# A change to a kernel

A Trainium2 kernel in raw Bass. Each change is traced through the code before it is run; then its result is given, and at the end why.

## The inputs

From the reference program:

~~~python
D_MODEL = 1024
BATCH = 1
SEQ = 512
DEPTH = 1
PLE_DIM = 256
D_MIX = D_MODEL
W_GRP = D_MIX // 4
N_HEADS_GRP = 4
HEAD_DIM = W_GRP // N_HEADS_GRP
GMLP_CHUNK = 128
RGLRU_CONV = 4
RGLRU_C = 8.0
HGRN_CHUNK = 64
POOL_WINDOWS = (2, 4, 8, 16)
D_FF = 2816
FFN_CONV = 3
EPS = 1e-6
COLS_A = 2 * W_GRP
COLS_B = 2 * W_GRP
COLS_C = 4 * W_GRP
COLS_D = W_GRP
OFF_B = COLS_A
OFF_C = OFF_B + COLS_B
OFF_D = OFF_C + COLS_C
D_PROJ = OFF_D + COLS_D
DEPTH_2 = 2
HEAD_DIM_2 = 64
ATTN_Q_HEADS = 8
ATTN_KV_HEADS = 2
ATTN_GROUP = ATTN_Q_HEADS // ATTN_KV_HEADS
ATTN_WIDTH = ATTN_Q_HEADS * HEAD_DIM_2
ATTN_KV_WIDTH = ATTN_KV_HEADS * HEAD_DIM_2
WINDOW = 128
ATTN_BLOCK = 128
RWKV_HEADS = 8
RWKV_WIDTH = RWKV_HEADS * HEAD_DIM_2
DECAY_LORA = 64
ICLR_LORA = 64
GATE_LORA = 128
RWKV_SIZES = (RWKV_WIDTH, RWKV_WIDTH, RWKV_WIDTH, DECAY_LORA, ICLR_LORA, GATE_LORA)
RWKV_COLS = sum(RWKV_SIZES)
RWKV_LN_EPS = 64e-5
RET_HEADS = 8
RET_WIDTH = RET_HEADS * HEAD_DIM_2
RET_CHUNK = 128
def setup_inputs(seed=0):
    out = dict(first_inputs(seed))
    for name, value in second_inputs(seed + 1).items():
        if name != "x":
            out[name + "_2"] = value
    return out
def setup_inputs(seed=0):
    import zlib
    import numpy as np
    out = dict(_drawn_inputs(seed))
    spreads = {}
    factors = {'a_ln_g': 8.0,
     'a_ln_b': 7.787,
     'b_ba': 8.0,
     'b_bx': 8.0,
     'c_norm_g': 5.286,
     'norm2_g': 2.71,
     'norm3_g': 26.327,
     'attn_q_norm_g_2': 8.0,
     'attn_k_norm_g_2': 8.0,
     'attn_sinks_2': 147.906,
     'rwkv_w2_2': 8.0,
     'rwkv_a0_2': 3.614,
     'rwkv_k_k_2': 7.183,
     'rwkv_k_a_2': 5.912,
     'rwkv_lnx_g_2': 6.065,
     'rwkv_lnx_b_2': 5.984,
     'norm2_g_2': 2.706}
    for name, (base, spread) in spreads.items():
        noise = np.random.default_rng([zlib.crc32(name.encode()), seed]).standard_normal(out[name].shape)
        drawn = base * np.exp(spread * noise) if base else spread * noise
        out[name] = jnp.asarray(drawn.astype(out[name].dtype))
    for name, factor in factors.items():
        out[name] = (out[name] * factor).astype(out[name].dtype)
    return out
~~~

## The kernel

This version passes the check below. Parts that the changes do not touch are left out, as marked.

~~~python
from contextlib import ExitStack
import numpy as np
import concourse.bass as bass
from concourse import mybir
F32, F32R, U32 = mybir.dt.float32, mybir.dt.float32r, mybir.dt.uint32
ACT, ALU = mybir.ActivationFunctionType, mybir.AluOpType
AX = mybir.AxisListType
P = 128
T = 512
NT = T // P
D = 1024
DC = D // P
LAYERS = 2
HD = 64
CH = 64
FFC = 2816 // P
PARTS = (8, 8, 6)
EPS = 1e-6
LN_EPS = 64e-5
# ... lines 20 to 23 left out
RW_PAIRS, RET_PAIRS, AT_PAIRS = 7, 8, 3
LAYER_PAIRS = RW_PAIRS + RET_PAIRS + AT_PAIRS + O_PAIRS + X_OUT + FFN_PAIRS
G_N1, G_N2, G_N3, G_FIN, G_L = 0, 1, 2, 3, 4
V_MU, V_W0, V_A0, V_KK, V_KA, V_RK, V_LNG, V_LNB, V_GQ, V_GK, V_SINK = 0, 14, 18, 22, 26, 30, 34, 38, 42, 43, 44
# ... lines 28 to 30 left out
def shape_constants():
# ... lines 32 to 37 left out
    c["eps"] = np.tile(np.array([EPS, LN_EPS]), (P, 1))
# ... lines 39 to 78 left out
def build(nc, dram, out):
    ctx = ExitStack()
    with ctx:
        at = [16512]
        def place(name, shape, dt=F32, offset=None):
            n = 4 * int(np.prod(shape))
            if offset is None:
                offset = at[0]
                at[0] += (n + 31) // 32 * 32
            return nc.alloc_sbuf_tensor_at(name, [P, *shape], dt, offset=offset), offset
        x, _ = place("x", (DC, T))
        xg_hi, _ = place("xg_hi", (DC, T), F32R)
        xg_lo, _ = place("xg_lo", (DC, T), F32R)
        junk, _ = place("junk", (1,))
        raw, _ = place("raw", (2, DC * P))
        w_hi, _ = place("w_hi", (2, DC * P), F32R)
        w_lo, _ = place("w_lo", (2, DC * P), F32R)
        rstd, _ = place("rstd", (T,))
        sumsq, _ = place("sumsq", (T,))
        K = {}
        for name, shape in KEEP:
            K[name], _ = place(name, shape)
        base = at[0]
        for name, shape in FIRST:
            K[name], _ = place(name, shape, U32 if name == "hgmask" else F32)
        z, _ = place("z", (18, T))
        y_hi, _ = place("y_hi", (DC, T), F32R)
        y_lo, _ = place("y_lo", (DC, T), F32R)
        m1 = {}
        for name, shape in (("ta", (2, T)), ("tb", (2, T)), ("tc", (2, T)), ("td", (2, T + 16)), ("te", (2, T)), ("tf", (2, T)),
                            ("tg", (2, T)), ("th", (2, T))):
            m1[name], _ = place("m1_" + name, shape)
        att, _ = place("att", (2, 2, 4, P))
        sml, _ = place("sml", (64,))
        S1, _ = place("S1", (2, P))
        assert at[0] <= 229376, at[0]
        at[0] = base
        for name, shape in RWKV:
            K[name], _ = place(name, shape)
        end = at[0]
        at[0] = base
        for name, shape in RETAT:
            K[name], _ = place(name, shape)
        at[0] = max(end, at[0])
# ... lines 123 to 126 left out
        y1_hi, _ = place("y1_hi", (4, T), F32R, offset=rw_at)
        y1_lo, _ = place("y1_lo", (4, T), F32R, offset=rw_at + C4)
        z_at, _ = place("z_at", (6, T), offset=rw_at + 2 * C4)
        y2_hi, _ = place("y2_hi", (4, T), F32R, offset=rt_at)
        y2_lo, _ = place("y2_lo", (4, T), F32R, offset=rt_at + C4)
        hid_hi, _ = place("hid_hi", (DC, T), F32R, offset=rt_at)
        hid_lo, _ = place("hid_lo", (DC, T), F32R, offset=rt_at + 2 * C4)
        emb_at = base + 24 * 1024
        emb_hi, _ = place("emb_hi", (2, T), F32R, offset=emb_at)
        emb_lo, _ = place("emb_lo", (2, T), F32R, offset=emb_at + C4 // 2)
        emb, _ = place("emb", (2, T), F32, offset=emb_at + C4)
        assert emb_at + 3 * C4 // 2 <= rt_at and base + 4 * sum(int(np.prod(shape)) for _, shape in FIRST) <= emb_at
        rw = {}
        for name, shape in (("AR", (4, 2, P)), ("bon", (4, P)), ("sq", (4, P)), ("tokB", (T,)),
                            ("tokK", (T,)), ("tokV", (T,)), ("tokA", (T,)), ("W", (T,)), ("U", (T,)), ("S", (4, P)),
                            ("pc", (4, 2))):
            rw[name], _ = place("rw_" + name, shape)
        lo_at, hi_at = at[0], at[0] + 2 * C4
# ... lines 145 to 147 left out
        for k, name in enumerate(("G", "X", "Y", "TL")):
# ... lines 149 to 151 left out
        assert hi_at + 2 * C4 <= 229376, hi_at
        at[0] = scratch
        mixed, _ = place("mixed", (DC, T))
        ffn = {}
        for name in ("sq", "t", "act", "h"):
            ffn[name], _ = place("ffn_" + name, (T,))
        mixer = at[0]
        for name, shape in (("pad", (2, T + 2)), ("cv", (2, T))):
            ffn[name], _ = place("ffn_" + name, shape)
        rstd_fin, sumsq_fin = ffn["cv"][:, 0, :], ffn["cv"][:, 1, :]
        at[0] = mixer
        rt = {}
        for name, shape in (("t1", (4, P)), ("t2", (4, P)), ("qr", (4, P)), ("kr", (4, P)), ("qx", (4, P)),
# ... lines 165 to 178 stand in the diff
            return ctx.enter_context(nc.semaphore(name))
        raw_in = [sem(f"raw_in{s}") for s in range(2)]
        w_split = [sem(f"w_split{s}") for s in range(2)]
        hi_done = [sem(f"hi_done{s}") for s in range(2)]
        slot_done = [sem(f"slot_done{s}") for s in range(2)]
# ... lines 184 to 190 left out
        pool_turn, act_turn, pe_turn, dve_turn = sem("pool_turn"), sem("act_turn"), sem("pe_turn"), sem("dve_turn")
        s1 = {n: sem("b1_" + n) for n in (
            "z", "vT", "iev", "act1", "vn", "wm", "sv", "conv", "ri", "sig", "la", "ea", "mlt", "scan", "hx", "hl", "lf", "lv",
            "ex", "qk", "sc", "scev", "kh", "khT", "khv", "o", "kv", "st", "on", "os", "osq", "pool", "dwy", "sqr",
            "gel", "sil")}
        s2 = {n: sem("rw_" + n) for n in (
            "z", "lora_in", "lora", "pre", "sig", "kkr", "nrm_in", "nrm", "rn", "root", "L", "exp", "opk", "ops", "tr", "tok",
            "sc", "scev", "g1", "x", "xev", "tl", "y", "yi", "xg", "xgev", "w", "wev", "ah", "ahev", "u", "uev", "sread", "st", "stev", "yo",
            "ysb", "ysum", "yc", "ysq", "yvar", "yroot", "done")}
# ... lines 200 to 206 stand in the diff
            return ap.unsqueeze(2).to_broadcast([ap.shape[0], ap.shape[1], n])
        def mid(ap, n):
            return ap.unsqueeze(1).to_broadcast([ap.shape[0], n, ap.shape[1]])
        def r3(ap, k):
            return ap.rearrange("p (a b) -> p a b", a=k)
        def bits(ap):
            return ap.bitcast(F32)
        def tile_of(t, a, k, n):
            return t[:, a:a + k, bass.ts(n, P)]
        block = ctx.enter_context(nc.Block())
        @block.sync
        def _(sp):
            def load(pairs, names, I0, index=None, from_pair=0):
                def one(i):
                    for s in range(2):
                        src = dram[names[s]] if index is None else dram[names[s]][index]
                        n = src.shape[-1]
                        sp.wait_ge(w_split[s], I0 + i + 1)
                        sp.sem_inc(pe_turn, 1)
                        sp.dma_start(raw[:, s, 0:n], src[i + from_pair, s] if len(src.shape) == 4 else src[i + from_pair]).then_inc(raw_in[s], 16)
                with sp.Fori(0, pairs) as i:
# ... lines 228 to 243 left out
            with sp.Fori(0, LAYERS) as l:
                I = B1_PAIRS + l * LAYER_PAIRS
                sp.dma_start(K["vec2"][:], dram["vec2"][l]).then_inc(layer_in, 16)
                for name, _ in RWKV:
                    sp.dma_start(K[name][:], dram[name][l] if len(dram[name].shape) > 1 + len(dict(RWKV)[name]) else dram[name]).then_inc(layer_in, 16)
                for n, name in ((RW_PAIRS, "w2_rw"), (RET_PAIRS, "w2_ret"), (AT_PAIRS, "w2_at")):
                    load(n, (name, name), I, l); I = I + n
                sp.wait_ge(s2["done"], l * NT + NT)
                sp.sem_inc(pe_turn, 1)
# ... lines 253 to 264 left out
        def _(pool):
            for s in range(2):
                pool.sem_inc(w_split[s], 1)
            def split(pairs, widths, I0):
                with pool.Fori(0, pairs) as i:
                    for s in range(2):
# ... lines 271 to 278 left out
                        nc.gpsimd.tensor_tensor(w_lo[:, s, 0:n], raw[:, s, 0:n], bits(w_hi[:, s, 0:n]),
                                                ALU.subtract).then_inc(w_split[s], 1)
# ... lines 281 to 295 left out
        def _(pe):
# ... lines 297 to 301 left out
            def slot(s, I, a, chunks):
                hi, lo = a
                pe.wait_ge(w_split[s], I + 2)
                pe.wait_ge(acc_free[s], I + 1)
                pe.sem_inc(pe_turn, 1)
                n = len(chunks)
                for m, v in ((0, hi), (0, lo), (1, hi)):
                    w = (w_hi, w_lo)[m]
                    for k, c in enumerate(chunks):
                        last = mm(acc[s][:], w[:, s, k * P:(k + 1) * P], v[:, c, :], v is hi and m == 0 and k == 0, m == 1 and k == n - 1)
                    if v is lo:
                        last.then_inc(hi_done[s], 1)
                last.then_inc(slot_done[s], 1)
            def late(s, I, a, chunks, ready, count, order=None):
                pe.wait_ge(w_split[s], I + 2)
                pe.wait_ge(acc_free[s], I + 1)
                pe.sem_inc(pe_turn, 1)
                n = len(chunks)
                for i, k in enumerate(order or range(n)):
                    w, c = slice(k * P, (k + 1) * P), chunks[k]
                    pe.wait_ge(ready, count + i + 1)
                    pe.sem_inc(pe_turn, 1)
# ... lines 324 to 337 left out
            def slots(pairs, I0, a, chunks):
                with pe.Fori(0, pairs) as i:
                    for s in range(2):
                        slot(s, I0 + i, a, chunks)
            xg, hid, yy, em = (xg_hi, xg_lo), (hid_hi, hid_lo), (y_hi, y_lo), (emb_hi, emb_lo)
            y1, y2, four = (y1_hi, y1_lo), (y2_hi, y2_lo), range(4)
            full = range(DC)
            def stats(count):
                pe.wait_ge(sumsq_ready, count)
                pe.sem_inc(pe_turn, 1)
# ... lines 348 to 357 left out
            def head_sums(o, v):
                return mm(o, K["headones"][:], v, True, True)
# ... lines 360 to 366 left out
            def transposed(b, src):
# ... lines 368 to 371 left out
                last.then_inc(s1["vT"], 1)
# ... lines 373 to 401 left out
            count = 0
            for lev in range(8):
                pe.wait_ge(s1["qk"], lev + 1)
                for half in range(2):
                    if count >= 2:
                        pe.wait_ge(s1["scev"], count - 1)
# ... lines 408 to 417 left out
                    last.then_inc(s1["sc"], 1)
# ... lines 419 to 430 left out
            for n in range(NT):
# ... lines 432 to 447 left out
                last.then_inc(s1["kv"], 1)
# ... lines 449 to 463 left out
            with pe.Fori(0, LAYERS) as l:
# ... lines 465 to 467 left out
                pe.sem_inc(pe_turn, 1)
                pe.wait_ge(layer_in, load_wait * (1 + len(RWKV)) * (l + 1))
                pe.sem_inc(pe_turn, 1)
                with pe.Fori(0, NT) as n:
                    it, F = l * NT + n, I + 2 * n
                    def after(name, k, per=1):
                        pe.wait_ge(s2[name], it * per + k)
                        pe.sem_inc(pe_turn, 1)
# ... lines 476 to 484 left out
                    head_sums(bank[1][:], rw["bon"][:].rearrange("p a b -> p (a b)")).then_inc(s2["nrm"], 1)
# ... lines 486 to 492 left out
                            nc.tensor.transpose(bank[b][:, j * P:(j + 1) * P], rw[src][:, j, :], K["ident"][:])
# ... lines 494 to 496 left out
                    for h in range(8):
# ... lines 498 to 504 left out
                        mm(b[:, 2 * P:4 * P], rw["KT"][r, j, :], ar, True, True).then_inc(s2["sc"], 1)
# ... lines 506 to 512 left out
                    for lev in range(1, 6):
# ... lines 514 to 522 left out
                        for half in range(2):
# ... lines 524 to 529 left out
                            last.then_inc(s2["xg"], 1)
# ... lines 531 to 539 left out
                    for c in range(2):
# ... lines 541 to 559 left out
                        for j in range(4):
                            js = slice(j * P, (j + 1) * P)
# ... lines 562 to 565 left out
                        j, p = h // 2, h % 2
                        o = bank[0][p * HD:(p + 1) * HD, j * P:(j + 1) * P]
                        last = mm(o, rw["U"][:, h * HD:(h + 1) * HD], rw["SC"][:, h, 1, :], False, h == 7, True)
                    last.then_inc(s2["yo"], 1)
                    after("ysb", 1)
                    head_sums(r3(bank[2][:], 4), tile_of(z_rw, 4, 4, n)).then_inc(s2["ysum"], 1)
# ... lines 572 to 578 stand in the diff
                pe.sem_inc(pe_turn, 1)
                with pe.Fori(0, NT) as n:
                    it, F = l * NT + n, I + 2 * n
                    def after(name, k, per=1):
                        pe.wait_ge(s3[name], it * per + k)
                        pe.sem_inc(pe_turn, 1)
                    pe.wait_ge(s3["z"], l + 1)
                    after("rev", 1, 2)
                    mm(bank[0][:], K["swap"][:], tile_of(z_rt, 0, 4, n), True, True)
                    mm(bank[1][:], K["swap"][:], tile_of(z_rt, 4, 4, n), True, True).then_inc(s3["sw"], 1)
                    after("vf", 1)
                    for j in range(4):
                        last = nc.tensor.transpose(bank[5][:, j * P:(j + 1) * P], rt["o"][:, j, :], K["ident"][:])
                    last.then_inc(s3["vT"], 1)
                    slot(0, F, xg, full)
                    after("rot", 1)
                    for p in range(2):
                        r = slice(p * HD, (p + 1) * HD)
                        for j in range(4):
                            mm(bank[2 + p][:, j * P:(j + 1) * P], rt["kr"][r, j, :], rt["qr"][r, j, :], True, True)
                    for j in range(4):
                        last = nc.tensor.transpose(bank[4][:, j * P:(j + 1) * P], rt["kr"][:, j, :], K["ident"][:])
                    last.then_inc(s3["sc"], 1)
                    slot(1, F, y1, four)
                    after("kz", 1)
                    after("vt", 1)
                    for j in range(4):
                        js = slice(j * P, (j + 1) * P)
# ... lines 607 to 611 left out
                    for j in range(4):
                        js = slice(j * P, (j + 1) * P)
                        last = mm(bank[1][:, js], rt["kz"][:, js], rt["vt"][:, js], True, True)
                    last.then_inc(s3["o"], 1)
                    after("osb", 1)
                    head_sums(bank[5][:], rt["sq"][:].rearrange("p a b -> p (a b)")).then_inc(s3["osum"], 1)
# ... lines 618 to 623 stand in the diff
                    it, F = l * NT + n, I + 2 * n
# ... lines 625 to 652 stand in the diff
                        j, p = h // 2, h % 2
# ... lines 654 to 660 stand in the diff
                pe.sem_inc(pe_turn, 1)
                with pe.Fori(0, DC) as j:
                    slot(0, I + j, xg, full)
                    slot(1, I + j, y1, four)
                I = I + DC
                hid0 = FFC + l * (DC + FFC)
# ... lines 667 to 669 left out
        def _(dve):
# ... lines 671 to 673 left out
            def tt(o, a, b, op=ALU.mult):
                return v.tensor_tensor(o, a, b, op)
            def done(s, I):
                dve.wait_ge(slot_done[s], I + 2)
            def splitted(hi, lo, src):
                v.tensor_copy(hi, src)
                dve.drain()
                return tt(lo, src, bits(hi), ALU.subtract)
            def norm_chunk(j, gain):
                v.tensor_scalar(ffn["t"][:], x[:, j, :], gain, None, ALU.mult)
                tt(ffn["sq"][:], x[:, j, :], x[:, j, :])
# ... lines 685 to 688 left out
                tt(xg_lo[:, j, :], ffn["t"][:], bits(xg_hi[:, j, :]), ALU.subtract).then_inc(xg_ready, 1)
# ... lines 690 to 696 left out
            def add_to_x(I0, gain=None, final=False):
# ... lines 698 to 700 left out
                with dve.Fori(0, X_OUT) as i:
                    for s in range(2):
                        j = 2 * i + s
                        done(s, I0 + i)
                        tt(x[:, j, :], x[:, j, :], acc[s][:], ALU.add).then_inc(acc_free[s], 1)
# ... lines 706 to 717 left out
            def swiglu(I, pre0, gain):
                for k, n in enumerate(PARTS):
                    with dve.Fori(0, n) as i:
# ... lines 721 to 723 left out
                        scaled(1, I + i, ffn["sq"][:]).then_inc(acc_free[1], 1)
# ... lines 725 to 732 left out
            def ms(ap, val=0.0):
                return v.memset(ap, val)
# ... lines 735 to 887 left out
            def chosen(lev):
                for half in range(2):
                    dve.wait_ge(s1["sc"], 2 * lev + half + 1)
# ... lines 891 to 895 left out
            for lev in range(7):
# ... lines 897 to 903 left out
                if lev == 1:
                    dve.wait_ge(s1["vT"], 2)
                decayed(lev)
                dve.sem_inc(s1["qk"], 1)
                if lev > 0:
                    chosen(lev - 1)
            dve.sem_inc(s1["qk"], 1)
# ... lines 911 to 958 left out
            for n in range(NT):
                dve.wait_ge(s1["kv"], n + 1)
# ... lines 961 to 1069 left out
            vec2 = K["vec2"]
            def pcol(k, n=4):
                return vec2[:, k:k + n]
            with dve.Fori(0, LAYERS) as l:
# ... lines 1074 to 1097 left out
                def after(name, it, k, per=1):
                    dve.wait_ge(s2[name], it * per + k)
                def say(name, k=1):
                    dve.drain()
                    dve.sem_inc(s2[name], k)
# ... lines 1103 to 1118 left out
                def rwkv_tile(n, before):
                    it, F = l * NT + n, I + 2 * n
                    def take(s, k):
                        scaled(s, F + k, z_rt[:, bass.ds(4 * n + 2 * k + s, 1), :].rearrange("p a b -> p (a b)")).then_inc(acc_free[s], 1)
# ... lines 1123 to 1152 left out
                    v.tensor_scalar(rw["sq"][:], r3(bank[0][:], 4), 1e-24, None, ALU.max)
# ... lines 1154 to 1188 left out
                    for lev in range(1, 6):
# ... lines 1190 to 1193 left out
                        for half in range(2):
                            after("y", it, 2 * (lev - 1) + half + 1, 10)
                            tt(rw["Y"][:, 4 * half:4 * half + 4], r3(bank[3 + half][:], 4), mid(K["ident"][:], 4), ALU.add)
                            say("yi")
                    if before is not None:
                        gated(before)
                    for c in range(2):
                        after("sread", it, c + 1, 2)
                        tt(rw["S"][:], rw["S"][:], bc(rw["pc"][:, :, c], P))
                        dve.drain()
                        after("st", it, c + 1, 2)
                        for p in range(2):
                            r = slice(p * HD, (p + 1) * HD)
                            tt(rw["S"][r, :, r], rw["S"][r, :, r], r3(bank[1][r, :], 4)[:, :, r], ALU.add)
                        say("stev")
                    after("yo", it, 1)
                    dve.sem_inc(dve_turn, 1)
                    v.tensor_copy(zk, r3(bank[0][:], 4))
                    say("ysb")
                    after("ysum", it, 1)
                    v.scalar_tensor_tensor(zk, r3(bank[2][:], 4), -1.0 / HD, zk, ALU.mult, ALU.add)
                    dve.drain()
                    tt(r3(rw["U"][:], 4), zk, zk)
                    say("ysq")
                rwkv_tile(0, None)
                with dve.Fori(1, NT) as n:
                    rwkv_tile(n, n - 1)
                normalised(NT - 1)
# ... lines 1222 to 1230 stand in the diff
                    dve.drain()
                    dve.sem_inc(o_gate, 1)
                def branch(i, first, dst):
                    dve.wait_ge(o_sig, l * O_PAIRS + i + 1)
                    done(1, first + i)
                    tt(dst, acc[1][:], ffn["act"][:]).then_inc(acc_free[1], 1)
                    dve.drain()
                O = I
                dve.wait_ge(retat_in, load_wait * len(RETAT) * (l + 1))
                ms(rt["R"][:])
                dve.drain()
                dve.sem_inc(s3["z"], 1)
                with dve.Fori(0, NT) as n:
                    it = l * NT + n
                    def after(name, k, per=1):
                        dve.wait_ge(s3[name], it * per + k)
                    def say(name, k=1):
                        dve.drain()
                        dve.sem_inc(s3[name], k)
                    say("rev")
                    cosn, sinn = (mid(K[k][:, bass.ts(n, P)], 4) for k in ("cos", "sin"))
                    for a, dst in ((0, "qr"), (4, "kr")):
                        tt(rt["t1"][:], tile_of(z_rt, a, 4, n), cosn)
# ... lines 1254 to 1261 left out
                    gate(2 * n, O)
                    after("sc", 1)
                    for p in range(2):
                        tt(rt["ST"][:, p], r3(bank[2 + p][:], 4), K["dmat"][:, p])
                    tt(r3(rt["kz"][:], 8), r3(bank[4][:], 8), bc(K["zeta"][:], HD))
                    say("kz")
                    branch(2 * n, O, mixed[:, 2 * n, :])
                    after("o", 1)
                    v.tensor_copy(rt["o"][:], r3(bank[0][:], 4))
                    dve.drain()
                    tt(rt["sq"][:], rt["o"][:], rt["o"][:])
                    say("osb")
                    tt(rt["R"][:], rt["R"][:], bc(K["cdecay"][:], P))
                    dve.drain()
                    for p in range(2):
                        r = slice(p * HD, (p + 1) * HD)
                        tt(rt["R"][r, :, r], rt["R"][r, :, r], r3(bank[1][r, :], 4)[:, :, r], ALU.add)
                    say("rev")
                    after("root", 1)
                    tt(rt["o"][:], rt["o"][:], rt["sq"][:])
                    dve.drain()
                    after("silu", 1)
                    tt(rt["o"][:], rt["o"][:], rt["gs"][:])
                    dve.drain()
                    splitted(tile_of(y2_hi, 0, 4, n), tile_of(y2_lo, 0, 4, n), rt["o"][:])
# ... lines 1287 to 1296 stand in the diff
                        dve.wait_ge(s4[name], it * per + k)
                    def add_branch(k):
                        j = 2 * n + k
                        branch(DC + j, O, ffn["sq"][:])
                        tt(mixed[:, j, :], mixed[:, j, :], ffn["sq"][:], ALU.add)
                        dve.drain()
# ... lines 1303 to 1348 stand in the diff
                    v.tensor_copy(an["o"][:], r3(bank[4][:], 4))
                    dve.drain()
                    splitted(tile_of(y1_hi, 0, 4, n), tile_of(y1_lo, 0, 4, n), an["o"][:])
                    say("done")
                with dve.Fori(0, DC) as j:
                    gate(2 * DC + j, O)
                    branch(2 * DC + j, O, ffn["h"][:])
                    tt(ffn["h"][:], ffn["h"][:], mixed[:, j, :], ALU.add)
# ... lines 1357 to 1363 left out
                ms(rstd_fin, 1.0)
# ... lines 1365 to 1367 left out
        def _(act):
            def fn(o, i, f, **kw):
                return nc.scalar.activation(o, i, f, **kw)
            def rsqrt(o, sums, n, eps=None):
                if eps is None:
                    fn(o, sums, ACT.Ln)
                else:
                    fn(o, sums, ACT.Ln, scale=1.0 / n, bias=K["eps"][:, eps:eps + 1])
                act.drain()
                return fn(o, o, ACT.Exp, scale=-0.5)
            def log_table():
                fn(junk[:], K["eps"][:, 0:1], ACT.Ln)
            def roots(count):
                act.wait_ge(stat_ready, count)
                act.sem_inc(act_turn, 1)
                rsqrt(rstd[:], bank[5][:], D, 0).then_inc(root_ready, 1)
            def gates(n, pre0, f, src="t"):
                with act.Fori(0, n) as i:
                    act.wait_ge(h_pre, pre0 + i + 1)
                    act.sem_inc(act_turn, 1)
# ... lines 1388 to 1397 left out
            fn(lp[2], lp[1], ACT.Exp).then_inc(s1["ea"], 1)
# ... lines 1399 to 1406 left out
            act.wait_ge(s1["vT"], 1)
# ... lines 1408 to 1419 left out
            fn(inv, inv, ACT.Exp, scale=-1.0).then_inc(s1["scan"], 1)
            act.wait_ge(s1["lv"], 1)
            ag = sml[:, 48:56].rearrange("p (n c) -> p n c", n=NT)
            rsqrt(sml[:, 0:4], ag[:, :, 1], 1, 0).then_inc(s1["sqr"], 1)
            act.wait_ge(s1["hx"], 1)
            fn(m1["tb"][:], m1["tb"][:], ACT.Sqrt, scale=2.0).then_inc(s1["hl"], 1)
# ... lines 1426 to 1429 left out
            fn(m1["tf"][:], m1["tf"][:], ACT.Ln, bias=1.0).then_inc(s1["sil"], 1)
            act.wait_ge(s1["z"], 6)
            fn(z[:, 6:8, :], z[:, 6:8, :], ACT.Silu)
            act.wait_ge(s1["vT"], 2)
# ... lines 1434 to 1438 left out
            for lev in range(7):
                act.wait_ge(s1["ex"], lev + 1)
                e = m1[("ta", "tf")[lev % 2]]
                fn(e[:], e[:], ACT.Exp).then_inc(s1["hl"], 1)
            act.wait_ge(s1["ex"], 8)
            fn(m1["tf"][:], m1["td"][:, :, 0:T], ACT.Exp)
            fn(m1["ta"][:], m1["ta"][:], ACT.Exp).then_inc(s1["hl"], 1)
# ... lines 1446 to 1454 left out
            with act.Fori(0, LAYERS) as l:
                roots(2 * l + 5)
                act.wait_ge(s2["z"], l + 1)
                act.sem_inc(act_turn, 1)
                fn(z_rw[0:HD, 12, :], z_rw[0:HD, 12, :], ACT.Tanh)
                fn(z_rw[:, 13, :], z_rw[:, 13, :], ACT.Sigmoid).then_inc(s2["lora_in"], 1)
                with act.Fori(0, NT) as n:
                    it = l * NT + n
                    def after(name, k, per=1):
                        act.wait_ge(s2[name], it * per + k)
                        act.sem_inc(act_turn, 1)
# ... lines 1466 to 1472 left out
                    fn(rw["Dl"][:], rw["Dl"][:], ACT.Exp, scale=-DECAY).then_inc(s2["exp"], 1)
                    log_table()
                    after("rn", 1)
                    rsqrt(rw["sq"][:], rw["sq"][:], 1).then_inc(s2["root"], 1)
                    after("tr", 1)
                    fn(rw["tokB"][:], bank[0][:], ACT.Copy)
                    fn(rw["tokK"][:], bank[1][:], ACT.Copy)
                    fn(rw["tokV"][:], bank[2][:], ACT.Copy)
                    fn(rw["tokA"][:], bank[5][:], ACT.Copy).then_inc(s2["tok"], 1)
                    for half in range(2):
                        after("x", half + 1, 2)
                        fn(rw["X"][:, 4 * half:4 * half + 4], r3(bank[half][:], 4), ACT.Copy).then_inc(s2["xev"], 1)
                    for lev in range(1, 6):
                        for half in range(2):
                            after("xg", 2 * (lev - 1) + half + 1, 10)
                            if lev < 5:
                                fn(rw["X"][:, 4 * half:4 * half + 4], r3(bank[half][:], 4), ACT.Copy)
                            fn(rw["G"][:, 4 * half:4 * half + 4], r3(bank[(2, 5)[half]][:], 4), ACT.Copy).then_inc(s2["xgev"], 1)
                    after("w", 1)
                    fn(rw["W"][:], bank[3][:], ACT.Copy).then_inc(s2["wev"], 1)
                    after("ah", 1)
                    fn(rw["bon"][:], r3(bank[5][:], 4), ACT.Copy).then_inc(s2["ahev"], 1)
                    for c in range(2):
                        cs = slice(c * CH, (c + 1) * CH)
                        after("u", c + 1, 2)
                        fn(rw["U"][cs, :], bank[(4, 3)[c]][cs, :], ACT.Copy).then_inc(s2["uev"], 1)
                    log_table()
                    after("yvar", 1)
                    rsqrt(rw["U"][:], bank[5][:], HD, 1).then_inc(s2["yroot"], 1)
                def gate_sigmoid(i):
# ... lines 1503 to 1508 stand in the diff
                    it = l * NT + n
                    def after(name, k, per=1):
                        act.wait_ge(s3[name], it * per + k)
                        act.sem_inc(act_turn, 1)
                    after("rev", 1, 2)
                    fn(rt["o"][:], tile_of(z_rt, 12, 4, n), ACT.Copy).then_inc(s3["vf"], 1)
                    fn(rt["gs"][:], tile_of(z_rt, 8, 4, n), ACT.Silu).then_inc(s3["silu"], 1)
                    after("vT", 1)
                    fn(rt["vt"][:], bank[5][:], ACT.Copy).then_inc(s3["vt"], 1)
                    gate_sigmoid(2 * n)
# ... lines 1519 to 1549 stand in the diff
                roots(2 * l + 6)
                gates(FFC, FFC + PE_PAIRS + l * FFC, ACT.Silu)
def slots(w, order=None):
    k, n = w.shape[0] // P, w.shape[1] // P
    s = w.reshape(k, P, n, P).transpose(2, 1, 0, 3)
    if order is not None:
        s = s[np.asarray(order)]
    return np.ascontiguousarray(s).reshape(-1, 2, P, k * P)
# ... lines 1558 to 1561 left out
def block_diagonal(w):
    o = np.zeros((P, 2, P), w.dtype)
    for h in range(4):
        p = slice((h % 2) * HD, (h % 2 + 1) * HD)
        o[p, h // 2, p] = w[h]
    return o
def lay_out(a):
# ... lines 1569 to 1580 left out
    def ffn(name, up, down):
        pairs, at = slots(up, both), 0
# ... lines 1583 to 1602 left out
    for l in range(LAYERS):
# ... lines 1604 to 1614 left out
        gate, up = slots(w["w_ffn_gate"]).reshape(FFC, P, DC * P), slots(w["w_ffn_up"]).reshape(FFC, P, DC * P)
        pairs, at = np.stack([gate, up], 1), 0
# ... lines 1617 to 1643 left out
~~~

## The check

Each version is built for the chip and then run in the instruction-level simulator with its race detector on. The run must end, and the outputs must be finite and agree with the reference within bounds. A version can fail by a data race, a semaphore race, a deadlock, NaN or inf, wrong values, a read of memory that it has not written, or a refusal by the build. The simulator fills memory that was never written with NaN and refuses most reads of bytes that still belong to an earlier tile. The race detector takes semaphore waits and drains, with what follows from them, as order. Queue order serves between TensorE's matmuls and transposes, except in the row-tile case below; on another engine it does not order a compute instruction's write after an earlier compute instruction's read, whatever the distance. It also counts as data races, when nothing orders them, two engines on one PSUM bank and 32-partition quadrant, reads included; two matmuls from different row tiles of one tiling mode into one bank and quadrant; and two Pool instructions in which different Q7 cores both read or both write the same 16 partitions, the cores being counted from each operand's start partition. A wait on an engine's compute instruction covers its earlier compute instructions. Most reads of SBUF or PSUM bytes last written under another tensor's name are refused, padding included.

## Change 1, to the kernel above

~~~diff
--- before.py
+++ after.py
@@ -165,14 +165,19 @@
                             ("kz", (T,)), ("vt", (T,)), ("R", (4, P)), ("o", (4, P)), ("ST", (2, 4, P)), ("sq", (4, P)),
                             ("gs", (4, P))):
             rt[name], _ = place("rt_" + name, shape)
+        end_rt = at[0]
+        at[0] = mixer
+        an = {}
+        for name, shape in (("q", (4, P)), ("kw", (2, 2 * P)), ("v", (2, P)), ("s", (2, 4, 2 * P)), ("pT", (8, 2, P)), ("o", (4, P)), ("mx", (8,)),
+                            ("nm", (8,)), ("sum", (8,)), ("es", (8,))):
+            an[name], _ = place("an_" + name, shape)
+        at[0] = max(end_rt, at[0])
+        an["k"], _ = place("an_k", (2, P + T))
         assert at[0] <= 229376, at[0]
         at[0] = mixer
-        an = {}
-        for name, shape in (("sq", (5, P)), ("rs", (5, P)), ("q", (4, P)), ("k", (2, 2, P)), ("v", (2, P)), ("vf", (P,)),
-                            ("s", (2, 4, 2 * P)), ("pT", (8, 2, P)), ("o", (4, P)), ("mx", (8,)), ("nm", (8,)),
-                            ("sum", (8,)), ("es", (8,))):
-            an[name], _ = place("an_" + name, shape)
-        assert at[0] <= 229376, at[0]
+        an["rs"], _ = place("an_rs", (4, T))
+        an["sq"], _ = place("an_sq", (5, T))
+        assert at[0] <= end_rt, at[0]
         acc = [ctx.enter_context(nc.psum_tensor(f"acc{s}", [P, T], F32)) for s in range(2)]
         bank = [ctx.enter_context(nc.psum_tensor(f"bank{s}", [P, T], F32)) for s in range(6)]
         def sem(name):
@@ -200,7 +205,7 @@
         s3 = {n: sem("rt_" + n) for n in (
             "z", "sw", "vf", "vT", "rot", "sc", "st", "ktr", "kz", "vt", "o", "rev", "osb", "osum", "root", "silu", "done")}
         s4 = {n: sem("an_" + n) for n in (
-            "z", "vT", "sq", "ss", "root", "qk", "sc", "s", "mx", "p", "pn", "pT", "pTe", "o", "done", "dup")}
+            "sq", "ss", "root", "kn", "dup", "qc", "sc", "mx", "p", "pn", "pT", "pTe", "o", "done")}
         o_gate, o_sig = sem("o_gate"), sem("o_sig")
         load_wait = 16
         def bc(ap, n):
@@ -572,7 +577,24 @@
                     after("ysq", 1)
                     head_sums(bank[5][:], rw["U"][:]).then_inc(s2["yvar"], 1)
                 I = I + RET_PAIRS
-                slots(AT_PAIRS, I, xg, full); I = I + AT_PAIRS
+                for i in range(AT_PAIRS):
+                    for s in range(2):
+                        slot(s, I + i, xg, full)
+                    if i > 0:
+                        pe.wait_ge(s4["sq"], AT_PAIRS * l + i)
+                        pe.sem_inc(pe_turn, 1)
+                        for c in range(2 * i - 2, 2 * i):
+                            last = head_sums(bank[c][:], an["sq"][:, c, :])
+                        last.then_inc(s4["ss"], 1)
+                I = I + AT_PAIRS
+                pe.wait_ge(s4["sq"], AT_PAIRS * l + AT_PAIRS)
+                pe.sem_inc(pe_turn, 1)
+                head_sums(bank[4][:], an["sq"][:, 4, :])
+                for n in range(NT):
+                    last = nc.tensor.transpose(bank[5][:, n * P:(n + 1) * P], z_at[:, 5, n * P:(n + 1) * P], K["ident"][:])
+                last.then_inc(s4["ss"], 1)
+                pe.wait_ge(s4["root"], AT_PAIRS * l + AT_PAIRS)
+                pe.sem_inc(pe_turn, 1)
                 pe.wait_ge(s2["done"], l * NT + NT)
                 pe.sem_inc(pe_turn, 1)
                 pe.wait_ge(retat_in, load_wait * len(RETAT) * (l + 1))
@@ -618,6 +640,8 @@
                     slot(0, F + 1, xg, full)
                     slot(1, F + 1, y1, four)
                 I = I + 2 * NT
+                pe.wait_ge(s4["dup"], l + 1)
+                pe.sem_inc(pe_turn, 1)
                 pe.wait_ge(s3["done"], l * NT + NT)
                 pe.sem_inc(pe_turn, 1)
                 with pe.Fori(0, NT) as n:
@@ -625,28 +649,23 @@
                     def after(name, k, per=1):
                         pe.wait_ge(s4[name], it * per + k)
                         pe.sem_inc(pe_turn, 1)
-                    after("sq", 1)
-                    head_sums(bank[0][:], an["sq"][:, 0:4, :].rearrange("p a b -> p (a b)"))
-                    head_sums(bank[1][:, 0:P], an["sq"][:, 4, :]).then_inc(s4["ss"], 1)
-                    nc.tensor.transpose(bank[5][:, 0:P], an["vf"][:], K["ident"][:]).then_inc(s4["vT"], 1)
-                    slot(0, F, xg, full)
-                    after("qk", 1)
-                    after("dup", 1)
+                    after("qc", 1)
                     for p in range(2):
                         r = slice(p * HD, (p + 1) * HD)
                         for j in range(4):
                             last = mm(bank[2 * p + j // 2][:, (j % 2) * 2 * P:(j % 2 + 1) * 2 * P], an["q"][r, j, :],
-                                      an["k"][r, j // 2, :, :].rearrange("p a b -> p (a b)"), True, True)
-                    last.then_inc(s4["sc"], 1)
+                                      an["kw"][r, j // 2, :], True, True)
+                        last.then_inc(s4["sc"], 1)
+                    slot(0, F, xg, full)
                     slot(1, F, y2, four)
                     slot(0, F + 1, xg, full)
-                    after("pn", 1)
-                    for h in range(8):
-                        j, p = h // 2, h % 2
-                        for b in range(2):
-                            last = nc.tensor.transpose(bank[h // 2][:, (2 * p + b) * P:(2 * p + b + 1) * P],
-                                                       an["s"][:, p, j, b * P:(b + 1) * P], K["ident"][:])
-                    last.then_inc(s4["pT"], 1)
+                    for p in range(2):
+                        after("pn", p + 1, 2)
+                        for j in range(4):
+                            for b in range(2):
+                                last = nc.tensor.transpose(bank[2 * p + j // 2][:, (2 * (j % 2) + b) * P:(2 * (j % 2) + b + 1) * P],
+                                                           an["s"][:, p, j, b * P:(b + 1) * P], K["ident"][:])
+                        last.then_inc(s4["pT"], 1)
                     slot(1, F + 1, y2, four)
                     after("pTe", 1)
                     for h in range(8):
@@ -654,7 +673,7 @@
                         kv = h // 4
                         for b in range(2):
                             last = mm(bank[4][p * HD:(p + 1) * HD, j * P:(j + 1) * P], an["v"][:, b, kv * HD:(kv + 1) * HD],
-                                      an["pT"][:, h, b, :], b == 0, b == 1)
+                                      an["pT"][:, 4 * p + j, b, :], b == 0, b == 1)
                     last.then_inc(s4["o"], 1)
                 I = I + 2 * NT
                 pe.wait_ge(s4["done"], l * NT + NT)
@@ -1222,9 +1241,22 @@
                 dve.drain()
                 gated(NT - 1)
                 I = I + RET_PAIRS
-                with dve.Fori(0, AT_PAIRS) as i:
+                ms(an["k"][:, :, 0:P])
+                def normalise_queries(i):
+                    dve.wait_ge(s4["root"], AT_PAIRS * l + i + 1)
+                    for c in (2 * i, 2 * i + 1):
+                        v.scalar_tensor_tensor(z_at[:, c, :], z_at[:, c, :], pcol(V_GQ, 1), an["rs"][:, c, :], ALU.mult, ALU.mult)
+                for i in range(AT_PAIRS):
                     for s in range(2):
                         scaled(s, I + i, z_at[:, 2 * i + s, :]).then_inc(acc_free[s], 1)
+                    dve.drain()
+                    for c in (2 * i, 2 * i + 1):
+                        if c < 5:
+                            tt(an["sq"][:, c, :], z_at[:, c, :], z_at[:, c, :])
+                    dve.drain()
+                    dve.sem_inc(s4["sq"], 1)
+                    if i > 0:
+                        normalise_queries(i - 1)
                 I = I + AT_PAIRS
                 def gate(i, first):
                     scaled(0, first + i, ffn["t"][:]).then_inc(acc_free[0], 1)
@@ -1287,10 +1319,13 @@
                     gate(2 * n + 1, O)
                     branch(2 * n + 1, O, mixed[:, 2 * n + 1, :])
                     say("done")
-                ms(an["k"][:])
+                dve.wait_ge(s4["root"], AT_PAIRS * l + AT_PAIRS)
+                for kv in (1, 0):
+                    r = slice(kv * HD, (kv + 1) * HD)
+                    v.scalar_tensor_tensor(an["k"][r, kv, P:], z_at[r, 4, :], vec2[r, V_GK:V_GK + 1], an["k"][r, 0, P:], ALU.mult, ALU.mult)
                 ms(an["v"][:])
                 dve.drain()
-                dve.sem_inc(s4["z"], 1)
+                dve.sem_inc(s4["kn"], 1)
                 with dve.Fori(0, NT) as n:
                     it = l * NT + n
                     def after(name, k, per=1):
@@ -1303,46 +1338,35 @@
                     def say(name, k=1):
                         dve.drain()
                         dve.sem_inc(s4[name], k)
-                    zqk = tile_of(z_at, 0, 5, n)
-                    tt(an["sq"][:], zqk, zqk)
-                    v.tensor_copy(an["vf"][:], z_at[:, 5, bass.ts(n, P)])
-                    say("sq")
                     v.tensor_copy(an["v"][:, 0, :], an["v"][:, 1, :])
-                    v.tensor_copy(an["k"][:, :, 0, :], an["k"][:, :, 1, :])
-                    dve.drain()
-                    after("vT", 1)
-                    v.tensor_copy(an["v"][:, 1, :], bank[5][:, 0:P])
-                    after("root", 1)
-                    v.scalar_tensor_tensor(an["q"][:], tile_of(z_at, 0, 4, n), pcol(V_GQ, 1), an["rs"][:, 0:4, :], ALU.mult, ALU.mult)
-                    for kv in range(2):
-                        r = slice(kv * HD, (kv + 1) * HD)
-                        v.scalar_tensor_tensor(an["k"][r, kv, 1, :], z_at[r, 4, bass.ts(n, P)], vec2[r, V_GK:V_GK + 1], an["rs"][r, 4, :],
-                                               ALU.mult, ALU.mult)
-                    say("qk")
-                    gate(DC + 2 * n, O)
-                    after("sc", 1)
+                    dve.drain()
+                    v.tensor_copy(an["v"][:, 1, :], z_at[:, 5, bass.ts(n, P)])
                     mask = K["atmask"][:, n, :]
                     for p in range(2):
+                        hs = slice(4 * p, 4 * p + 4)
+                        after("sc", p + 1, 2)
                         for b in range(2):
                             v.scalar_tensor_tensor(an["s"][:, p, 2 * b:2 * b + 2, :], r3(bank[2 * p + b][:], 2), HD ** -0.5, mid(mask, 2),
                                                    ALU.mult, ALU.add)
-                    dve.drain()
-                    s8 = an["s"][:].rearrange("p a b c -> p (a b) c")
-                    v.tensor_reduce(an["mx"][:], s8, AX.X, ALU.max)
-                    dve.drain()
-                    tt(an["mx"][:], an["mx"][:], pcol(V_SINK, 8), ALU.max)
-                    dve.drain()
-                    v.tensor_scalar(an["nm"][:], an["mx"][:], -1.0, None, ALU.mult)
-                    tt(an["es"][:], pcol(V_SINK, 8), an["mx"][:], ALU.subtract)
-                    say("mx")
+                        dve.drain()
+                        v.tensor_reduce(an["mx"][:, hs], an["s"][:, p], AX.X, ALU.max)
+                        dve.drain()
+                        tt(an["mx"][:, hs], an["mx"][:, hs], pcol(V_SINK + 4 * p, 4), ALU.max)
+                        dve.drain()
+                        v.tensor_scalar(an["nm"][:, hs], an["mx"][:, hs], -1.0, None, ALU.mult)
+                        tt(an["es"][:, hs], pcol(V_SINK + 4 * p, 4), an["mx"][:, hs], ALU.subtract)
+                        say("mx")
+                    gate(DC + 2 * n, O)
+                    for p in range(2):
+                        hs = slice(4 * p, 4 * p + 4)
+                        after("p", p + 1, 2)
+                        tt(an["sum"][:, hs], an["sum"][:, hs], an["es"][:, hs], ALU.add)
+                        dve.drain()
+                        v.reciprocal(an["sum"][:, hs], an["sum"][:, hs])
+                        dve.drain()
+                        tt(an["s"][:, p], an["s"][:, p], bc(an["sum"][:, hs], 2 * P))
+                        say("pn")
                     add_branch(0)
-                    after("p", 1)
-                    tt(an["sum"][:], an["sum"][:], an["es"][:], ALU.add)
-                    dve.drain()
-                    v.reciprocal(an["sum"][:], an["sum"][:])
-                    dve.drain()
-                    tt(s8, s8, bc(an["sum"][:], 2 * P))
-                    say("pn")
                     gate(DC + 2 * n + 1, O)
                     add_branch(1)
                     after("o", 1)
@@ -1503,6 +1527,19 @@
                     act.wait_ge(o_gate, l * O_PAIRS + i + 1)
                     act.sem_inc(act_turn, 1)
                     fn(ffn["act"][:], ffn["t"][:], ACT.Sigmoid).then_inc(o_sig, 1)
+                def root_of(count, pairs):
+                    act.wait_ge(s4["ss"], AT_PAIRS * l + count)
+                    act.sem_inc(act_turn, 1)
+                    for o, b in pairs:
+                        fn(o, bank[b][:], ACT.Ln, scale=1.0 / HD, bias=K["eps"][:, 0:1])
+                    act.drain()
+                    for o, b in pairs:
+                        last = fn(o, o, ACT.Exp, scale=-0.5)
+                    return last
+                for i in range(2):
+                    root_of(i + 1, [(an["rs"][:, c, :], c) for c in (2 * i, 2 * i + 1)]).then_inc(s4["root"], 1)
+                root_of(3, [(an["k"][:, 0, P:], 4)])
+                fn(z_at[:, 5, :], bank[5][:], ACT.Copy).then_inc(s4["root"], 1)
                 act.wait_ge(s3["z"], l + 1)
                 act.sem_inc(act_turn, 1)
                 with act.Fori(0, NT) as n:
@@ -1519,31 +1556,33 @@
                     after("osum", 1)
                     rsqrt(rt["sq"][:], r3(bank[5][:], 4), HD, 0).then_inc(s3["root"], 1)
                     gate_sigmoid(2 * n + 1)
+                act.wait_ge(s4["kn"], l + 1)
+                act.sem_inc(act_turn, 1)
+                for kv in range(2):
+                    r, q = slice(kv * HD, (kv + 1) * HD), slice((1 - kv) * HD, (2 - kv) * HD)
+                    last = fn(an["k"][q, kv, P:], an["k"][r, kv, P:], ACT.Copy)
+                last.then_inc(s4["dup"], 1)
                 with act.Fori(0, NT) as n:
                     it = l * NT + n
                     def after(name, k, per=1):
                         act.wait_ge(s4[name], it * per + k)
                         act.sem_inc(act_turn, 1)
-                    after("ss", 1)
-                    rsqrt(an["rs"][:, 0:4, :], r3(bank[0][:], 4), HD, 0)
-                    rsqrt(an["rs"][:, 4, :], bank[1][:, 0:P], HD, 0).then_inc(s4["root"], 1)
-                    after("qk", 1)
-                    for kv in range(2):
-                        r, q = slice(kv * HD, (kv + 1) * HD), slice((1 - kv) * HD, (2 - kv) * HD)
-                        last = fn(an["k"][q, kv, 1, :], an["k"][r, kv, 1, :], ACT.Copy)
-                    last.then_inc(s4["dup"], 1)
+                    fn(an["kw"][:], an["k"][:, :, bass.ds(n * P, 2 * P)], ACT.Copy)
+                    fn(an["q"][:], tile_of(z_at, 0, 4, n), ACT.Copy).then_inc(s4["qc"], 1)
+                    for p in range(2):
+                        after("mx", p + 1, 2)
+                        fn(an["es"][:, 4 * p:4 * p + 4], an["es"][:, 4 * p:4 * p + 4], ACT.Exp)
+                        for h in range(4 * p, 4 * p + 4):
+                            s1h = an["s"][:, p, h % 4, :]
+                            fn(s1h, s1h, ACT.Exp, bias=an["nm"][:, h:h + 1], accum_out=an["sum"][:, h:h + 1])
+                        act.drain()
+                        act.sem_inc(s4["p"], 1)
                     gate_sigmoid(DC + 2 * n)
-                    after("mx", 1)
-                    s8 = an["s"][:].rearrange("p a b c -> p (a b) c")
-                    fn(an["es"][:], an["es"][:], ACT.Exp)
-                    for h in range(8):
-                        last = fn(s8[:, h, :], s8[:, h, :], ACT.Exp, bias=an["nm"][:, h:h + 1], accum_out=an["sum"][:, h:h + 1])
-                    act.drain()
-                    act.sem_inc(s4["p"], 1)
                     gate_sigmoid(DC + 2 * n + 1)
-                    after("pT", 1)
-                    for b in range(4):
-                        last = fn(an["pT"][:, 2 * b:2 * b + 2].rearrange("p a b c -> p (a b c)"), bank[b][:], ACT.Copy)
+                    for p in range(2):
+                        after("pT", p + 1, 2)
+                        for b in (2 * p, 2 * p + 1):
+                            last = fn(an["pT"][:, 2 * b:2 * b + 2].rearrange("p a b c -> p (a b c)"), bank[b][:], ACT.Copy)
                     last.then_inc(s4["pTe"], 1)
                 with act.Fori(0, DC) as i:
                     gate_sigmoid(2 * DC + i)
~~~

### Trace

1. Hunks in order.
 - Placement: the `an` tiles are re-laid from `mixer`; `an["k"]` grows to (2, 640) and sits after the `rt` and `an` blocks; `an["rs"]` (4,T) and `an["sq"]` (5,T) overlay `mixer`.
 - `s4` names: `z`, `vT`, `s`, `qk` go; `kn`, `qc` come.
 - PE, AT pairs: unrolled, with `head_sums` into banks 0..4, transposes into bank 5, `ss`, and a `root` wait. A `dup` wait comes before the attention loop.
 - PE, attention loop: `qc`, per-p `sc`, per-p `pn`/`pT`, and `pT` indexed `4 * p + j`.
 - DVE, AT pairs: memset of the first 128 columns of `k`, squares, `normalise_queries`. After RET: key scaling, `kn`.
 - DVE, attention loop: V copied from `z_at`, softmax in two halves.
 - ACT: `root_of` three times, the `dup` copies, then per tile `kw` and `q` copies, per-p `p` and `pT`.

2. Space. The `rt` tiles take t1 0, t2 2048, qr 4096, kr 6144, qx 8192, kz 10240, vt 12288, R 14336, o 16384, ST 18432, sq 22528, gs 24576, ending at 26624 bytes past `mixer`. The new `an` block is 2048+2048+1024+8192+8192+2048+4·32 = 23680, so `an["k"]` runs from 26624 to 31744. The removed block was 29312, so growth is 2432 bytes. `KEEP`, `RWKV`, `RETAT` and `scratch` are in left-out lines, so the total cannot be formed. `rs` plus `sq` is 18432, under `end_rt`.

3. Does the overlay lose live data? `sq` chunk 3 is at 14336, the bytes of `rt["R"]`; chunk 4 is at 16384, those of `rt["o"]`. DVE's `ms(rt["R"][:])` follows `normalise_queries(1)`, which waits `root` 2, hence `ss` 2, after PE read chunks 2 and 3. `rt["o"]` is first written by ACT, which already waited `ss` 3 in `root_of(3, ...)`. `rs` chunks are read by DVE up to `normalise_queries(1)`; `dve.drain()` follows the `R` memset before any later `rt` write by DVE. Both overlaps hold.

4. AT pairs, l = 0. DVE i=0: two `scaled`, drain, squares 0 and 1, drain, `sq`=1. PE i=1: slots, wait `sq` 1, sums into banks 0 and 1, `ss`=1. ACT: Ln, `act.drain()`, Exp, `root`=1. DVE i=1: `sq`=2, then waits `root` 1. PE i=2 gives `ss`=2; DVE i=2 squares only chunk 4 (`if c < 5`), `sq`=3, waits `root` 2. PE sums bank 4, transposes V into bank 5, `ss`=3; ACT gives `root`=3. Layer 1 adds 3 throughout. No cycle appears: each slot waits only for the preceding pair's `acc_free`.

5. Banks after that. The swaps into `bank[0]` and `bank[1]` come after PE's wait `s4["root"], AT_PAIRS * l + AT_PAIRS`, so ACT has finished reading banks 0..5. ACT's Copy over `z_at[:, 5, :]` follows PE's read through `ss` 3.

6. Key scaling on DVE. It waits `root` 3. kv=1 writes `k[64:128,1,P:]` from `k[64:128,0,P:]`; kv=0 updates `k[0:64,0,P:]` in place. The two SBUF inputs start on the same partition in each call, the layout the Trainium skill's VectorE page asks for. A drain then precedes `kn`. Columns 0:P of `k` were zeroed earlier by DVE, so tile 0's previous block is written memory.

7. ACT after `kn`. The duplicates are `last = fn(an["k"][q, kv, P:], an["k"][r, kv, P:], ACT.Copy)`: kv=0 writes `k[64:128,0,128:640]`, kv=1 writes `k[0:64,1,128:640]`, then `last.then_inc(s4["dup"], 1)`. The next ACT engine instruction, in trip n=0, is `fn(an["kw"][:], an["k"][:, :, bass.ds(n * P, 2 * P)], ACT.Copy)`. It reads columns 0..255 of both kv on all partitions, so columns 128..255 of both freshly written halves.
 Does anything order the read after the writes? `dup` is waited only by PE: `pe.wait_ge(s4["dup"], l + 1)`. Between the copies and the `kw` read stand the `Fori` and the definition of `after`; there is no call to `after`, no `act.drain()`, no ACT wait on `dup`.

8. Can ACT's queue order close it? The Trainium skill calls ScalarE's queue strict FIFO, but that is issue order. Its Vector engine page reports a read-after-write between consecutive instructions as stale without a semaphore, and gives the same result for a ScalarE accumulator output used as the next op's `scale`. The check takes waits and drains as order and grants queue order to TensorE. `rsqrt` and `root_of` in this very file put `act.drain()` between Ln and the Exp that reads it. Here the kv=1 copy and its reader are adjacent. PE's `dup` wait cannot help, since ACT does not depend on PE before trip 0's `kw` copy. The read-after-write stays open in both layers.

9. Later trips. At n=1, ACT has waited `mx` and `pT` in trip 0. Trip 0's `pT` follows PE's earlier `dup` wait, so by then the duplicates are ordered. Rewriting `kw` and `q` at n=1..3 follows PE's score reads through `pT`. Only trip 0 is exposed.

10. Attention loop. `sc` 1 covers banks 0 and 1, and DVE reads those while PE writes banks 2 and 3, so row tiles p=0 and p=1 never share a bank. The transpose of (p, j, b) lands in bank 2p+j//2 at block 2(j%2)+b; ACT's eviction of bank b to `pT[2b:2b+2]` puts it at 4p+j, which the value matmul reads. Sinks and `es` use the same 4p+j order. `pn` 1 follows DVE's reads of all four score banks. V's rewrite in the next trip follows `o`.

11. Waiting order in the loop. ACT does both `p` halves, then the two sigmoids, then `pT`; DVE does `mx` twice, gate, `pn` twice, branch, gate, branch; PE does slots, `pn`/`pT`, slot, `pTe`. Every wait has a producer that is not behind it. Each semaphore has one incrementing engine, so the counts are unambiguous.

12. Weighing. The `dup` copies followed directly by ACT's `kw` copy form a same-engine read of bytes just written, with no drain or wait, met on every schedule in layer 0 before the attention loop's first matmul. The unseen space total is the only other exposure, and its growth is small. The forecast is a data race on `an["k"]`.

Verdict before the run: it fails with a data race (chance of passing: 13 in 100).

### Result

The version failed with a data race.

~~~text
RaceCondition: Single-core race (core 0)
READ(an_k_174) without proper synchronization with prior op WRITE(an_k_174) which is Activation instruction #286, but this READ is only synchronized with Activation instructions through #285.
Prior Instruction I-8220 : ACT Activation out=[dt.float32@an_k_174_set+82048:[[1280, 64], [1, 512]]] in=[dt.float32@an_k_174_set+128:[[1280, 64], [1, 512]], 0, 1, 0] func=ActivationFunctionType.Copy 
Current Instruction I-8233 : ACT Activation out=[dt.float32@an_kw_165_set:[[512, 128], [1, 512]]] in=[dt.float32@an_k_174_set:R[Activation_tmp_8231][[1280, 128], [640, 2], [1, 256]], 0, 1, 0] func=ActivationFunctionType.Copy 
~~~

## Trying a fix

Step 7 found this race: WRITE #286 is the kv=0 duplicate, since 82048 = 64·1280 + 128 (partition 64, column 128). The reader I-8233 is the `an["kw"]` copy, which counts only through #285. A drain after both duplicates orders kv=1 too, before every trip.

~~~diff
--- before.py
+++ after.py
@@ -1563,4 +1563,5 @@
                     last = fn(an["k"][q, kv, P:], an["k"][r, kv, P:], ACT.Copy)
                 last.then_inc(s4["dup"], 1)
+                act.drain()
                 with act.Fori(0, NT) as n:
                     it = l * NT + n
~~~

The drain stands after both `an["k"]` duplicates and before the `Fori`, so trip 0's `kw` copy follows them in both layers. It changes no semaphore count and no space, and waits on no other engine, so it cannot add a deadlock. The remaining risk is a second fault that this early stop hid, in the overlays of `an["rs"]` and `an["sq"]` or in the split softmax; the printed waits there look complete. Chance of passing: 84 in 100.

The patched version passed the check.

The run confirms that the one `act.drain()` closes the race and that no further fault shows in the check; the patched version was not run on a chip. It cures the fault: the drain stands once per layer, outside the `Fori`. It gives up only the overlap of the duplicates with what follows on ScalarE, and the `q` copy did not need that order. An ACT wait on `dup` at the same place is another possible mend, which no run tested.

## Why change 1 failed

The deciding rule is the stated check: waits and drains give order, with what follows from them, and queue order serves between TensorE's matmuls and transposes, except in the row-tile case, but not between compute instructions of another engine, so ScalarE's own queue did not order this read after the write.

In the kernel before the change, the duplicates' first reader was PE, which had `after("dup", 1)`. The change moved that first reader onto ACT and left `dup` with PE.

Chip harm is unclear (not run): the Trainium skill's VectorE page reports stale same-engine reads measured on VectorE and for a ScalarE accumulator used as `scale`, while this pair is one ScalarE tile copy read by another.

The trace in hindsight. Steps 7 and 8 decided it, and their finding holds: "no `act.drain()`, no ACT wait on `dup`".

Step 4 is false in "each slot waits only for the preceding pair's `acc_free`": `slot` also has `pe.wait_ge(w_split[s], I + 2)`. Step 11 is false in "Each semaphore has one incrementing engine": `pe_turn` is incremented by both SP and PE. Step 8 is too broad in "ACT does not depend on PE before trip 0's `kw` copy": `root_of` waits on PE's `ss` before that; the claim holds between the `dup` copies and the `kw` copy, which is all the argument needs.

The sums of step 2 recount: 26624, 23680, 31744, 29312, growth 2432. Its total rested on left-out lines; the patched version keeps that layout and passed, so the space doubt is settled for the check. The overlays and bank uses of steps 3, 5 and 10 also stand unchanged there.

To carry over. When a change moves the first reader of a buffer onto the engine that writes it, and that engine is not TensorE, look for a drain or a wait on that engine itself between write and read. A semaphore that only PE waits on does not order ScalarE's next read, unless ScalarE first waits for something that follows, directly or through another engine, from what PE signals after that wait, as `pT` does from trip 1 on.
